# A change to a kernel

A Trainium2 kernel in Tile. Each change is traced through the code before it is run; then its result is given, and at the end why.

## The inputs

From the reference program:

~~~python
D_MODEL = 1024
BATCH = 1
SEQ = 1024
DEPTH = 1
RET_HEADS = 4
RET_DK = 256
RET_DV = 512
RET_CHUNK = 128
RET_QK_W = RET_HEADS * RET_DK
RET_V_W = RET_HEADS * RET_DV
ATT_GROUPS = ((128, 1), (512, 4), (2048, 16))
N_ATT_GROUPS = len(ATT_GROUPS)
ATT_HEADS_PER_GROUP = 4
ATT_HEAD_DIM = 128
ATT_GROUP_W = ATT_HEADS_PER_GROUP * ATT_HEAD_DIM
N_ATT_HEADS = N_ATT_GROUPS * ATT_HEADS_PER_GROUP
REL_BUCKETS = 32
REL_MAX_DIST = 2048
D_FF = 4 * D_MODEL
N_BRANCHES = 2
RMS_EPS = 1e-6
GN_EPS = 1e-5
ROPE_BASE = 10000.0
IN_SIZES = ([RET_QK_W, RET_QK_W, RET_V_W, RET_V_W]
            + [ATT_GROUP_W] * (3 * N_ATT_GROUPS)
            + [D_MODEL] * N_BRANCHES)
IN_COLS = sum(IN_SIZES)
IN_OFFSETS = [sum(IN_SIZES[:i + 1]) for i in range(len(IN_SIZES) - 1)]
kernel_name = "hybrid_retention_dilated_attn_block"
_drawn_inputs = setup_inputs
def setup_inputs(seed: int = 0) -> dict:
    key = jax.random.key(seed)
    ks = jax.random.split(key, 18)
    nrm = jax.random.normal
    f32 = jnp.float32
    return {
        "x": nrm(ks[0], (BATCH, SEQ, D_MODEL), f32),
        "c": nrm(ks[1], (BATCH, D_MODEL), f32),
        "w_ada": nrm(ks[2], (DEPTH, D_MODEL, 6 * D_MODEL), f32) * D_MODEL ** -0.5,
        "b_ada": nrm(ks[3], (DEPTH, 6 * D_MODEL), f32) * 0.02,
        "norm1_g": 1.0 + 0.02 * nrm(ks[4], (DEPTH, D_MODEL), f32),
        "w_in": nrm(ks[5], (DEPTH, D_MODEL, IN_COLS), f32) * D_MODEL ** -0.5,
        "rel_bias": nrm(ks[6], (REL_BUCKETS, N_ATT_HEADS), f32) * 0.5,
        "ret_gn_g": 1.0 + 0.02 * nrm(ks[7], (DEPTH, RET_V_W), f32),
        "ret_gn_b": 0.02 * nrm(ks[8], (DEPTH, RET_V_W), f32),
        "w_ret_out": nrm(ks[9], (DEPTH, RET_V_W, D_MODEL), f32) * RET_V_W ** -0.5,
        "w_att_out": nrm(ks[10], (DEPTH, ATT_GROUP_W, D_MODEL), f32) * ATT_GROUP_W ** -0.5,
        "w_o": nrm(ks[11], (DEPTH, D_MODEL, D_MODEL), f32) * D_MODEL ** -0.5,
        "norm2_g": 1.0 + 0.02 * nrm(ks[12], (DEPTH, D_MODEL), f32),
        "w_ff1": nrm(ks[13], (DEPTH, D_MODEL, D_FF), f32) * D_MODEL ** -0.5,
        "w_ff2": nrm(ks[14], (DEPTH, D_FF, D_MODEL), f32) * D_FF ** -0.5,
        "norm_f_g": 1.0 + 0.02 * nrm(ks[15], (D_MODEL,), f32),
    }
def setup_inputs(seed=0):
    import zlib
    import numpy as np
    out = dict(_drawn_inputs(seed))
    spreads = {}
    factors = {'norm1_g': 5.291,
     'ret_gn_g': 21.418,
     'ret_gn_b': 21.525,
     'norm2_g': 13.749,
     'norm_f_g': 21.063,
     'rel_bias': 14.762}
    for name, (base, spread) in spreads.items():
        noise = np.random.default_rng([zlib.crc32(name.encode()), seed]).standard_normal(out[name].shape)
        drawn = base * np.exp(spread * noise) if base else spread * noise
        out[name] = __import__('jax').numpy.asarray(drawn.astype(out[name].dtype))
    for name, factor in factors.items():
        out[name] = (out[name] * factor).astype(out[name].dtype)
    return out
~~~

## The kernel

This version passes the check below. Parts that the changes do not touch are left out, as marked.

~~~python
import math
from contextlib import ExitStack
import numpy as np
import concourse.bass as bass
import concourse.tile as tile
from concourse import mybir
from concourse._compat import with_exitstack
F32 = mybir.dt.float32
F32R = mybir.dt.float32r
AF = mybir.ActivationFunctionType
ALU = mybir.AluOpType
AX = mybir.AxisListType
P = 128
D = 1024
S = 1024
NK = D // P
H = 4
C = 128
NC = S // C
DV = 512
DFF = 4096
NEG = -1e30
RMS_EPS = 1e-6
GN_EPS = 1e-5
QSCALE = 128 ** -0.5
GROUPS = ((128, 1), (512, 4), (2048, 16))
GAMMA = [1.0 - 2.0 ** (-5.0 - h) for h in range(H)]
CS_ID = 0
CS_KDEC = 128
CS_QD = 132
CS_QD2 = 136
CS_ONE = 140
CS_MH = 141
CS_W = 149
VC_N1 = 0
VC_N2 = 8
VC_NF = 16
VC_BADA = 24
VC_GNG = 72
VC_GNB = 88
VC_W = 104
class Steps:
    def __init__(self, nc, pool, depth):
        self.nc, self.pool, self.depth = nc, pool, depth
        self.steps = []
    def add(self, body, loads=(), manual=False):
        self.steps.append((list(loads), body, manual))
    def run(self, pre):
        nc = self.nc
        flat = [ld for loads, _, _ in self.steps for ld in loads]
        raws = {}
        state = {"issued": 0, "used": 0, "hold": len(flat)}
        def issue(hold=None):
            state["hold"] = hold or state["hold"]
            while state["issued"] < min(state["hold"], state["used"] + self.depth):
                i = state["issued"]
                raw = self.pool.tile([P, 1024], F32, tag="raw", name=f"raw{i}")
                nc.sync.dma_start(raw, flat[i][0])
                raws[i] = raw
                state["issued"] += 1
        results = [[] for _ in self.steps]
        def prepare(s, room):
            if s >= len(self.steps):
                return
            loads = self.steps[s][0]
            while len(results[s]) < len(loads):
                prep = loads[len(results[s])][1]
                if getattr(prep, "weight", False):
                    if room == 0:
                        return
                    room -= 1
                results[s].append(prep(raws.pop(state["used"])))
                state["used"] += 1
                issue()
        pre(issue, lambda room: prepare(0, room), len(flat))
        for s, (loads, body, manual) in enumerate(self.steps):
            prepare(s, len(loads))
            mine = sum(getattr(p, "weight", False) for _, p in loads)
            args = [r for r in results[s] if r is not None]
            if manual:
                body(lambda room=3 - mine: prepare(s + 1, room), *args)
            else:
                prepare(s + 1, 3 - max(mine, 1))
                body(*args)
@with_exitstack
def block_kernel(ctx, tc, io, stop=None, dbg=None):
    nc = tc.nc
    ctx.enter_context(tc.manual_schedule())
    def fv(t):
        return t.bitcast(F32)
    dram = ctx.enter_context(tc.tile_pool(name="dram", bufs=1, space=bass.MemoryType.DRAM))
    cst = ctx.enter_context(tc.tile_pool(name="cst", bufs=1))
    wraw = ctx.enter_context(tc.tile_pool(name="wraw", bufs=3))
    whl = ctx.enter_context(tc.tile_pool(name="whl", bufs=3))
    psum = ctx.enter_context(tc.tile_pool(name="psum", bufs=2, space=bass.MemoryType.PSUM))
    def ps_mm(name):
        return psum.tile([P, 2, 512], F32, tag="mm", bufs=2, name=name)
    def ps_s(name, shape=(P, 512)):
        return psum.tile(list(shape), F32, tag="s", bufs=4, name=name)
    vec = cst.tile([P, VC_W], F32, name="vec")
    ct = cst.tile([P, CS_W], F32, name="ct")
    mods = cst.tile([P, 48], F32, name="mods")
    a1 = cst.tile([P, NK], F32, name="a1")
    a2 = cst.tile([P, NK], F32, name="a2")
    ident = ct[:, CS_ID:CS_ID + P]
    ones = ct[:, CS_ONE:CS_ONE + 1]
    mhalf = ct[:, CS_MH:CS_MH + 8]
    SH1, SC1, G1, SH2, SC2, G2 = (8 * i for i in range(6))
    steps = Steps(nc, wraw, 3)
    def split_w(raw):
        hi = whl.tile([P, 1024], F32R, tag="wh", name=raw.name + "h")
        lo = whl.tile([P, 1024], F32R, tag="wl", name=raw.name + "l")
        nc.scalar.copy(hi, raw)
        nc.vector.tensor_sub(lo, raw, fv(hi))
        return hi, lo
    split_w.weight = True
    def mm3(outs, w, xs, first, last):
        wh, wl = w
        for o, (xh, xl) in zip(outs, xs):
            nc.tensor.matmul(o, wl, xh, start=first, stop=False)
        for o, (xh, xl) in zip(outs, xs):
            nc.tensor.matmul(o, wh, xl, start=False, stop=False)
        for o, (xh, xl) in zip(outs, xs):
            nc.tensor.matmul(o, wh, xh, start=False, stop=last)
    def wk(w, k):
        return w[0][:, k * P:(k + 1) * P], w[1][:, k * P:(k + 1) * P]
    r0 = ExitStack()
    right0 = r0.enter_context(tc.tile_pool(name="right0", bufs=1, side="right"))
    cb = right0.tile([P, 1024], F32, name="cb")
    hpool_ctx = ExitStack()
    hpool = hpool_ctx.enter_context(tc.tile_pool(name="hpool", bufs=1))
    hh = [hpool.tile([P, S], F32R, name=f"hh{k}") for k in range(NK)]
    hl = [hpool.tile([P, S], F32R, name=f"hl{k}") for k in range(NK)]
    def halves(h, l):
        return [(h[:, :512], l[:, :512]), (h[:, 512:], l[:, 512:])]
    hx = [halves(hh[k], hl[k]) for k in range(NK)]
    decay = right0.tile([P, H * C], F32, name="decay")
    cs = right0.tile([P, 2, S], F32, name="cossin")
    st_ctx = ExitStack()
    spool = st_ctx.enter_context(tc.tile_pool(name="spool", bufs=1))
    xt = [spool.tile([P, S], F32, name=f"xt{k}") for k in range(NK)]
    rb1 = spool.tile([P, S], F32, name="rb1")
    bias_d = [[dram.tile([P, 384], F32, name=f"biasd{g}_{a}") for a in range(4)] for g in range(3)]
    early = []
    def early_mod():
        i = len(early)
        if i < 16:
            t = spool.tile([P, 1024], F32, tag="em", bufs=9, name=f"em{i}")
            nc.sync.dma_start(t, io["w_ada"][(SC1, SH1)[i % 2] + i // 2])
            early.append(t)
    def rstd_rows(acc, name, pool):
        nb = acc.shape[1] // P
        ss = ps_s(name + "ss")
        for b in range(nb):
            nc.tensor.matmul(ss[:, b:b + 1], acc[:, b * P:(b + 1) * P], ones, start=True, stop=True)
        rs = pool.tile([P, 8], F32, tag="rs", bufs=2, name=name + "rs")
        nc.vector.tensor_scalar(rs[:, :nb], ss[:, :nb], 1.0 / D, RMS_EPS, op0=ALU.mult, op1=ALU.add)
        nc.gpsimd.tensor_tensor(rs[:, :nb], rs[:, :nb], mhalf[:, :nb], op=ALU.pow)
        return rs
    def rstd_bcast(rs, b0, nb, name):
        rb = ps_s(name + "rb")
        for b in range(nb):
            nc.tensor.matmul(rb[:, b * P:(b + 1) * P], rs[:, b0 + b:b0 + b + 1].to_broadcast([P, P]),
                             ident, start=True, stop=True)
        return rb[:, :nb * P]
    bs1 = spool.tile([P, NK], F32, name="bs1")
    rel = spool.tile([P, 12], F32, name="rel")
    onehot = spool.tile([P, 3 * 384], F32, name="onehot")
    rows = spool.tile([P, 12, 384], F32, name="rows")
    crow = spool.tile([P, S], F32, tag="sq", bufs=2, name="crow")[:1]
    orow = spool.tile([P, S], F32, tag="sq", bufs=2, name="orow")[:1, :P]
    acc1 = spool.tile([P, S], F32, name="acc1")
    first = {}
    def startup(issue, prepare, n_loads):
        first["release"] = lambda: issue(n_loads)
        nc.vector.memset(rel, 0.0)
        nc.vector.memset(rel[32:33], 1.0)
        nc.vector.memset(orow, 1.0)
        nc.gpsimd.memset(onehot, 0.0)
        nc.sync.dma_start(crow, io["c"])
        nc.sync.dma_start(rel[:32], io["rel_bias"])
        for k in range(NK):
            nc.sync.dma_start(xt[k], io["xT"][k])
            if k == 2:
                nc.sync.dma_start(onehot[:33], io["onehot"])
        nc.sync.dma_start(ct, io["cst"])
        issue(1)
        early_mod()
        early_mod()
        nc.sync.dma_start(vec, io["vec"])
        issue(2)
        early_mod()
        early_mod()
        issue(3)
        for _ in range(5):
            early_mod()
        pc = ps_mm("pc")
        for j in range(2):
            nc.tensor.matmul(pc[:, j, :], orow, crow[:, j * 512:(j + 1) * 512], start=True, stop=True)
        nc.scalar.activation(cb, pc.rearrange("p a b -> p (a b)"), AF.Silu)
        for k in range(NK):
            for j in ((slice(0, S),) if k < NK - 1 else (slice(0, 512), slice(512, S))):
                if k == 0:
                    nc.scalar.activation(acc1, xt[k], AF.Square)
                else:
                    sq = spool.tile([P, S], F32, tag="sq", bufs=2, name=f"sq{k}")
                    nc.scalar.activation(sq[:, j], xt[k][:, j], AF.Square)
                    nc.vector.tensor_add(acc1[:, j], acc1[:, j], sq[:, j])
            copies, products = (((), ()), ((), ()), ((), (0, 1, 2)), ((0,), (3,)), ((1, 2), (4, 5)),
                                ((3, 4), (6, 7)), ((5, 6), (8,)), ((7, 8), (9,)))[k]
            for i in copies:
                bias_copy(i)
            for i in products:
                bias_row(i)
        rs = [rstd_rows(acc1[:, j * 512:(j + 1) * 512], f"n1{j}", spool) for j in range(2)]
        bias_copy(9)
        prepare(1)
        mod1(0)
        nc.vector.tensor_scalar_add(bs1, vec[:, VC_BADA + SC1:VC_BADA + SC1 + NK], 1.0)
        prepare(1)
        mod1_mul(1)
        for j in range(2):
            nc.scalar.copy(rb1[:, j * 512:(j + 1) * 512], rstd_bcast(rs[j], 0, 4, f"n1{j}"))
        for i in (10, 11):
            bias_row(i)
        h1_scale(0)
        first["low"]()
        h1_low(0)
        mod1_sum(1)
    def bias_row(i):
        first[i] = ps_s(f"pb{i}")
        nc.tensor.matmul(first[i][:, :384], rel[:, i:i + 1].to_broadcast([P, P]),
                         onehot[:, (i // 4) * 384:(i // 4 + 1) * 384], start=True, stop=True)
    def bias_copy(i):
        nc.scalar.copy(rows[:, i, :], first.pop(i)[:, :384])
    def mod1_mul(k):
        for i in (SC1 + k, SH1 + k) if k < NK else ():
            t = early[2 * k + (i < SC1)]
            if k == 0 or i >= SC1 and k not in (3, 5, 7):
                nc.vector.scalar_tensor_tensor(t, t, 1.0, cb, op0=ALU.mult, op1=ALU.mult, accum_out=mods[:, i:i + 1])
            else:
                nc.gpsimd.tensor_mul(t, t, cb)
                first["sum", k] = first.get(("sum", k), []) + [(t, i)]
    def mod1_sum(k, n=2):
        while n > 0 and first.get(("sum", k)):
            n -= 1
            t, i = first["sum", k].pop(0)
            nc.scalar.activation(t, t, AF.Identity, accum_out=mods[:, i:i + 1])
    def mod1(k):
        mod1_mul(k)
        mod1_sum(k)
    def mod_prep(i):
        def prep(raw):
            nc.vector.scalar_tensor_tensor(raw, raw, 1.0, cb, op0=ALU.mult, op1=ALU.mult,
                                           accum_out=mods[:, i:i + 1])
            nc.vector.tensor_add(mods[:, i:i + 1], mods[:, i:i + 1], vec[:, VC_BADA + i:VC_BADA + i + 1])
        return prep
    def mod_load(i):
        return io["w_ada"][i], mod_prep(i)
    def h1_scale(k):
        sh = mods[:, SH1 + k:SH1 + k + 1]
        nc.vector.tensor_add(sh, sh, vec[:, VC_BADA + SH1 + k:VC_BADA + SH1 + k + 1])
        nc.vector.scalar_tensor_tensor(a1[:, k:k + 1], mods[:, SC1 + k:SC1 + k + 1], bs1[:, k:k + 1],
                                       vec[:, VC_N1 + k:VC_N1 + k + 1], op0=ALU.add, op1=ALU.mult)
        t = xt[k]
        nc.vector.scalar_tensor_tensor(t, t, a1[:, k:k + 1], rb1, op0=ALU.mult, op1=ALU.mult)
        nc.scalar.activation(hh[k], t, AF.Identity, bias=sh)
    def h1_low(k):
        nc.vector.scalar_tensor_tensor(hl[k], xt[k], mods[:, SH1 + k:SH1 + k + 1], fv(hh[k]),
                                       op0=ALU.add, op1=ALU.subtract)
    def proj_mm(ps, w, ks=range(NK)):
        outs = ps if isinstance(ps, list) else [ps[:, 0, :], ps[:, 1, :]]
        for k in ks:
            mm3(outs, wk(w, k), hx[k], k == 0, k == NK - 1)
    def proj_gen(ps, w):
        for k in range(NK):
            proj_mm(ps, w, [k])
            yield
    def at(gen, n, call):
        for i, _ in enumerate(gen):
            if i == n:
                call()
            yield
    def drain(gen):
        for _ in gen:
            pass
    def weave(main, n, fill, m, lag=0, rest=True):
        done = 0
        for i, _ in enumerate(main):
            while i >= lag and done * (n - lag) < (i + 1 - lag) * m:
                next(fill, None)
                done += 1
        if rest:
            drain(fill)
    ret_ctx = ExitStack()
    R = {}
    def open_ret():
        st_ctx.close()
        R["p"] = ret_ctx.enter_context(tc.tile_pool(name="ret", bufs=1, reuse_waits="tile"))
        R["state"] = R["p"].tile([P, 2, DV], F32, name="state")
        R["sh"] = R["p"].tile([P, 2, DV], F32R, name="stateh")
        R["sl"] = R["p"].tile([P, 2, DV], F32R, name="statel")
    def etile(name, dt=F32):
        return R["p"].tile([P, 1024], dt, tag="E", bufs=8, name=name)
    def vtile(name, dt=F32):
        return R["p"].tile([P, 1024], dt, tag="V", bufs=8, name=name)
    u_d = [dram.tile([P, S], F32, name=f"u{i}") for i in range(16)]
    hd = {}
    def new_head(h):
        hd.clear()
        hd["qk"] = R["p"].tile([P, 4, S], F32, tag="qk", name=f"qk{h}")
    def flat(ps):
        return ps.rearrange("p a b -> p (a b)")
    def rot1(h, i, ps, t=slice(0, S)):
        qk = hd["qk"]
        v = flat(ps) if t == slice(0, S) else ps
        nc.vector.tensor_mul(qk[:, 2 * i, t], v, cs[:, 0, t])
        nc.vector.tensor_mul(qk[:, 2 * i + 1, t], v, cs[:, 1, t])
    def rot2(h, i, ps):
        qk = hd["qk"]
        t3, t4 = vtile(f"t3_{h}{i}"), vtile(f"t4_{h}{i}")
        nc.vector.tensor_mul(t3, flat(ps), cs[:, 1, :])
        nc.vector.tensor_mul(t4, flat(ps), cs[:, 0, :])
        nc.gpsimd.tensor_sub(qk[:, 2 * i, :], qk[:, 2 * i, :], t3)
        nc.gpsimd.tensor_add(qk[:, 2 * i + 1, :], qk[:, 2 * i + 1, :], t4)
    def wv_prep(raw):
        hi, lo = etile(raw.name + "vh", F32R), etile(raw.name + "vl", F32R)
        nc.scalar.copy(hi, raw)
        nc.vector.tensor_sub(lo, raw, fv(hi))
        return hi, lo
    def jit_qk(h, c):
        p = R["p"]
        src = hd["qk"][:, :, c * C:(c + 1) * C]
        t = p.tile([P, 2, 4, C], F32R, tag="j", bufs=2, name=f"j{h}{c}")
        nc.scalar.copy(t[:, 0], src)
        nc.gpsimd.tensor_sub(t[:, 1], src, fv(t[:, 0]))
        hd["j", c] = t
    def s_kt(h, c):
# ... lines 339 to 341 left out
        for i in range(2):
            nc.tensor.matmul(ps[:, :2 * C], t[:, 0, 2 + i, :], t[:, :, i, :], start=i == 0, stop=False,
                             skip_group_check=True)
            nc.tensor.matmul(ps[:, :C], t[:, 1, 2 + i, :], t[:, 0, i, :], start=False, stop=i == 1,
                             skip_group_check=True)
        pk = ps_s(f"kT{h}{c}", (P, 2, P)) if c < NC - 1 else None
        if pk is not None:
            for i in range(2):
                nc.tensor.transpose(pk[:, i, :], hd["qk"][:, 2 + i, c * C:(c + 1) * C], ident)
        sm = p.tile([P, C], F32, tag="sm", bufs=1, name=f"sm{h}{c}")
        smh = p.tile([P, C], F32R, tag="smh", bufs=2, name=f"smh{h}{c}")
        sml = p.tile([P, C], F32R, tag="sml", bufs=2, name=f"sml{h}{c}")
# ... lines 354 to 359 left out
        if pk is not None:
            kd = ct[:, CS_KDEC + h:CS_KDEC + h + 1]
            kh = p.tile([P, 2, P], F32R, tag="kh", bufs=1, name=f"kh{h}{c}")
            kl = p.tile([P, 2, P], F32R, tag="kl", bufs=1, name=f"kl{h}{c}")
# ... lines 364 to 366 left out
    def v_proj(h, wv):
# ... lines 368 to 374 left out
        for c in range(NC):
            ps = ps_s(f"v{h}{c}")
            tok = slice(c * C, (c + 1) * C)
            for k in range(NK):
                w = wv[k // 2]
                ws = slice((k % 2) * 512, (k % 2) * 512 + 512)
                nc.tensor.matmul(ps, hl[k][:, tok], w[0][:, ws], start=k == 0, stop=False)
                nc.tensor.matmul(ps, hh[k][:, tok], w[1][:, ws], start=False, stop=False)
                nc.tensor.matmul(ps, hh[k][:, tok], w[0][:, ws], start=False, stop=k == NK - 1)
            nc.scalar.copy(vh[c], ps)
            nc.vector.tensor_sub(vl[c], ps, fv(vh[c]))
# ... lines 386 to 389 left out
        hd["on"] = [etile(f"on{h}{e}") for e in range(4)]
    def on_T(h, c):
        po = ps_s(f"oT{h}{c}", (P, 4, P))
        on = hd["o", c]
        for e in range(4):
            nc.tensor.transpose(po[:, e, :], on[:, e * P:(e + 1) * P], ident)
        for e in range(4):
            nc.scalar.copy(hd["on"][e][:, c * C:(c + 1) * C], po[:, e, :])
    def u_final(h):
        for e in range(4):
            i = h * 4 + e
            t = hd["on"][e]
            nc.scalar.activation(t, t, AF.Identity, scale=vec[:, VC_GNG + i:VC_GNG + i + 1],
                                 bias=vec[:, VC_GNB + i:VC_GNB + i + 1])
            (nc.gpsimd if e % 2 == 0 else nc.vector).tensor_mul(t, t, hd["srg"][e])
            nc.sync.dma_start(u_d[i], t)
    def chunk(h, c, ahead, w=None):
# ... lines 407 to 416 left out
        if c < NC - 1:
            kh, kl = hd["k", c]
            for i in range(2):
                kv = ps_s(f"kv{h}{c}{i}")
                mm3([kv], (kh[:, i, :], kl[:, i, :]), [(vh, vl)], True, True)
                kvs.append(kv)
        proj_mm(hd["rgp"], hd["rgw"], ks[:2])
# ... lines 424 to 433 left out
        if c > 0:
            t = hd["j", c]
            for i in range(2):
                mm3([po], (t[:, 0, i, :], t[:, 1, i, :]), [(sh[:, i, :], sl[:, i, :])], i == 0, False)
        mm3([po], hd["s", c], [(vh, vl)], c == 0, True)
        if c < NC - 1:
            for i in range(2):
# ... lines 441 to 447 left out
        bn = p.tile([P, 6], F32, tag="bn", bufs=2, name=f"bn{h}{c}")
        ba = p.tile([P, 2], F32, tag="ba", bufs=2, name=f"ba{h}{c}")
        gr = p.tile([P, 1], F32, tag="gr", bufs=2, name=f"gr{h}{c}")
# ... lines 451 to 455 left out
        on = p.tile([P, DV], F32, tag="on", bufs=1, name=f"onm{h}{c}")
# ... lines 457 to 460 left out
    def head_tail(h):
        on_T(h, NC - 1)
        u_final(h)
    def wsplit(ap):
        return ap, split_w
# ... lines 466 to 508 left out
    def early_split(raw):
        hi = whl.tile([P, 1024], F32R, tag="wh", name=raw.name + "h")
        lo = whl.tile([P, 1024], F32R, tag="wl", name=raw.name + "l")
        nc.scalar.copy(hi, raw)
        first["w"] = hi, lo
        first["low"] = lambda: nc.vector.tensor_sub(lo, raw, fv(hi))
        return hi, lo
    early_split.weight = True
    def step_third(w):
        open_ret()
        new_head(0)
        rot1(0, 0, first["ps"][0])
        rot2(0, 0, first["ps"][1])
        for j, ps in enumerate(first["ps"][2]):
            rot1(0, 1, ps, slice(512 * j, 512 * j + 512))
    steps.add(step_first, [wsplit(io["w_rq"][0]), (io["w_rq"][1], early_split)], manual=True)
    steps.add(step_third, [(io["w_rk"][0], early_split)])
    def qk_step(h, which, i):
        def body(w):
            ps = ps_mm(f"qkp{h}{which}{i}")
            if which == 0 and i == 0:
                proj_mm(ps, w, range(0, 4))
                on_T(h - 1, NC - 1)
                proj_mm(ps, w, range(4, 8))
                u_final(h - 1)
                new_head(h)
            else:
                proj_mm(ps, w)
            (rot1, rot2)[i](h, which, ps)
# ... lines 538 to 540 left out
    def run_v(h):
        def body(*ws):
            v_proj(h, ws)
        return body
    for h in range(H):
        for which in range(2):
            for i in range(2):
                if h == 0 and (which, i) != (1, 1):
                    continue
                src = io["w_rq"] if which == 0 else io["w_rk"]
                steps.add(qk_step(h, which, i), [wsplit(src[2 * h + i])])
        steps.add(run_v(h), [(io["w_rv"][4 * h + j], wv_prep) for j in range(4)])
        for c in range(NC):
            steps.add((lambda h, c: lambda ahead, *w: chunk(h, c, ahead, *w))(h, c),
                      ([wsplit(io["w_rg"][4 * h + c // 2])] if c % 2 == 0 else []) + [mod_load(later_mods[8 * h + c])],
                      manual=True)
    A = {}
    att_ctx = ExitStack()
    right_ctx = ExitStack()
    def open_att():
        ret_ctx.close()
        r0.close()
        A["r1"] = right_ctx.enter_context(tc.tile_pool(name="right1", bufs=1, side="right", reuse_waits="tile"))
        A["p"] = att_ctx.enter_context(tc.tile_pool(name="att", bufs=1, reuse_waits="tile"))
    def ring(name, dt=F32R):
        return A["p"].tile([P, 1024], dt, tag="ring", bufs=8, name=name)
    GW = (1920, 1536, 1024)
    def pslice(g, t, blk):
        if g == 0:
            return (t[:, 0:128], 1) if blk == 0 else (t[:, 128 + 256 * (blk - 1):128 + 256 * blk], 2)
        if g == 1:
            r, n = blk // 2, blk % 2
            return (t[:, 384 * r:384 * r + 128], 1) if n == 0 else (t[:, 384 * r + 128:384 * r + 384], 2)
        return t[:, 128 * blk:128 * (blk + 1)], 1
    def tok(g, blk):
        if g == 0:
            return slice(128 * blk, 128 * blk + 128)
        if g == 1:
            r, n = blk // 2, blk % 2
            return slice(512 * n + r, 512 * n + r + 509, 4)
        return slice(blk, blk + 1017, 8)
    def keys(g, blk):
        if g == 0 and blk > 0:
            return slice(128 * (blk - 1), 128 * (blk + 1))
        if g == 1 and blk % 2 == 1:
            return slice(blk // 2, blk // 2 + 1021, 4)
        return tok(g, blk)
    SB = {
# ... lines 589 to 592 left out
    def bias_load(pair):
        bt = A["p"].tile([P, 1280], F32, tag="bias", name=f"bias{pair}")
# ... lines 595 to 606 left out
    def bias_of(g, a, full):
        bt = A["bias"]
        if g < 2:
            b = bt[:, 512 * g + 256 * a:512 * g + 256 * a + 256]
            return b if full else b[:, 128:256]
        return bt[:, 1024 + 128 * a:1024 + 128 * a + 128]
    def att_q(pair, g, a, w, ps, is_q):
        t = "q" if is_q else "k"
        hi, lo = ring(f"{t}h{pair}{g}{a}"), ring(f"{t}l{pair}{g}{a}")
        if is_q:
            nc.scalar.mul(hi, flat(ps), QSCALE)
            nc.vector.scalar_tensor_tensor(lo, flat(ps), QSCALE, fv(hi), op0=ALU.mult, op1=ALU.subtract)
        else:
            nc.scalar.copy(hi, flat(ps))
            nc.vector.tensor_sub(lo, flat(ps), fv(hi))
        A[t, g, a] = (hi, lo)
    def scores_gen(pair, g, a):
        p = A["p"]
        (qh, ql), (kh, kl) = A["q", g, a], A["k", g, a]
        t = p.tile([P, GW[g]], F32, tag=f"P{g}", bufs=2, name=f"P{pair}{g}{a}")
        A["P", g, a] = t
        for bank in SB[g]:
# ... lines 629 to 631 left out
            for blk in bank:
                n = pslice(g, t, blk)[1] * 128
                mm3([ps[:, col:col + n]], (qh[:, tok(g, blk)], ql[:, tok(g, blk)]),
                    [(kh[:, keys(g, blk)], kl[:, keys(g, blk)])], True, True)
                cols.append((col, n))
                col += n
            n = cols[0][1]
            if all(x[1] == n for x in cols):
                if g == 0:
                    b0 = bank[0]
                    out = t[:, 128 + 256 * (b0 - 1):128 + 256 * (b0 + 1)].rearrange("p (b x) -> p b x", b=2)
                elif g == 1:
                    r0_, o = bank[0] // 2, 128 * (bank[0] % 2)
                    out = t.rearrange("p (r x) -> p r x", r=4)[:, r0_:r0_ + len(bank), o:o + n]
                else:
                    out = t[:, 128 * bank[0]:128 * (bank[0] + 4)].rearrange("p (b x) -> p b x", b=4)
                nb = len(bank)
                nc.vector.tensor_add(out, ps[:, :col].rearrange("p (b x) -> p b x", b=nb),
                                     bias_of(g, a, n == 256)[:, None, :].to_broadcast([P, nb, n]))
# ... lines 651 to 654 left out
    def scores_end(pair, g, a):
        p, t, st = A["p"], A["P", g, a], A["st"]
        if g == 0:
            nc.vector.reduce_max(st[:, g, 0:1, a], t[:, 0:128], axis=AX.X)
            nc.vector.reduce_max(st[:, g, 1:8, a], t[:, 128:].rearrange("p (b x) -> p b x", b=7), axis=AX.X)
        elif g == 1:
            tv = t.rearrange("p (r x) -> p r x", r=4)
            sv = st[:, g].rearrange("p (r n) x -> p r n x", n=2)
# ... lines 663 to 666 left out
        ng = p.tile([P, 8], F32, tag="ng", bufs=2, name=f"ng{pair}{g}{a}")
# ... lines 668 to 671 left out
    def v_half(pair, g, j, w):
        ps = ps_mm(f"va{pair}{g}{j}")
        A["vps", g, j] = ps
        for half in range(2):
            for b in range(4):
                tk = tok(g, 4 * j + b)
                o = ps[:, b // 2, (b % 2) * 256:(b % 2) * 256 + 256]
                for k in range(4 * half, 4 * half + 4):
                    ws = slice((k % 4) * 256, (k % 4) * 256 + 256)
                    wh, wl = w[half][0][:, ws], w[half][1][:, ws]
                    nc.tensor.matmul(o, hl[k][:, tk], wh, start=k == 0 and b % 2 == 0, stop=False, skip_group_check=True)
                    nc.tensor.matmul(o, hh[k][:, tk], wl, start=False, stop=False, skip_group_check=True)
                    nc.tensor.matmul(o, hh[k][:, tk], wh, start=False, stop=k == NK - 1, skip_group_check=True)
                yield
    def v_out(pair, g, j):
        if g == 0:
            hi, lo = (A["r1"].tile([P, S], F32R, tag="att", bufs=8, name=f"{n}{pair}{g}{j}") for n in ("vh", "vl"))
        else:
            hi, lo = ring(f"vh{pair}{g}{j}"), ring(f"vl{pair}{g}{j}")
        ps = A["vps", g, j]
        for i in range(2):
            cs = slice(512 * i, 512 * i + 512)
            nc.scalar.copy(hi[:, cs], ps[:, i, :])
            nc.vector.tensor_sub(lo[:, cs], ps[:, i, :], fv(hi[:, cs]))
        A["v", g, j] = (hi, lo)
    def vblk(g, blk, a, i):
        t = A["v", g, blk // 4][i]
        o = (blk % 4) * 256 + a * 128
        return t[:, o:o + 128]
    def natural(t, g, x):
        if g == 0:
            ap = [[x, P], [P * x, 8], [1, x]]
        elif g == 1:
            ap = [[4 * x, P], [x, 4], [512 * x, 2], [1, x]]
        else:
            ap = [[8 * x, P], [x, 8], [1, x]]
        return bass.AP(tensor=t.tensor, offset=t.offset, ap=ap)
    def blocks(t, g):
        return t.rearrange("p (r n) x -> p r n x", n=2) if g == 1 else t
    def stats_out(pair, g):
        if g == 1:
            A["stn"] = A["p"].tile([P, 3, 8, 4], F32, tag="stn", name=f"stn{pair}")
        d = dram.tile([S, 4], F32, name=f"std{pair}{g}")
        nc.sync.dma_start(natural(d, g, 4), blocks(A["st"][:, g], g))
        nc.sync.dma_start(A["stn"][:, g], natural(d, 0, 4))
    def weights(pair):
        p, st = A["p"], A["st"]
        stn = [st[:, 0], A["stn"][:, 1], A["stn"][:, 2]]
        mx = p.tile([P, 8, 2], F32, tag="mx", name=f"mx{pair}")
        wt = p.tile([P, 3, 8, 2], F32, tag="wt", name=f"wt{pair}")
        pr = p.tile([P, 3, 8, 2], F32, tag="pr", name=f"pr{pair}")
        sm = p.tile([P, 8, 2], F32, tag="ssum", name=f"ssum{pair}")
        wg = p.tile([P, 2, 8, 2], F32, tag="wg", name=f"wg{pair}")
# ... lines 725 to 737 left out
        for g in (1, 2):
            d = dram.tile([S, 2], F32, name=f"wtd{pair}{g}")
# ... lines 740 to 742 left out
    def pscale(g, a):
        t, w = A["P", g, a], A["w", g]
        for blk in range(8):
            v = pslice(g, t, blk)[0]
            if a == 0:
                nc.vector.tensor_scalar_mul(v, v, w[:, blk, a:a + 1])
            else:
                nc.scalar.mul(v, v, w[:, blk, a:a + 1])
        A["scaled", g, a] = True
    PT = {
        0: [[(0, 0, 0), (1, 0, 0), (1, 1, 1), (2, 0, 1)], [(2, 1, 2), (3, 0, 2), (3, 1, 3), (4, 0, 3)],
# ... lines 754 to 757 left out
    def pv_tr(pair, g, a, bank):
        p, t = A["p"], A["P", g, a]
        pt = ps_s(f"pt{pair}{g}{a}{bank[0]}")
        for i, (q, half, k) in enumerate(bank):
            nc.tensor.transpose(pt[:, i * 128:(i + 1) * 128], pslice(g, t, q)[0][:, half * 128:half * 128 + 128], ident)
        n = len(bank) * 128
        ph = p.tile([P, 512], F32R, tag="pth", bufs=3, name=f"pth{pair}{g}{a}{bank[0]}")
        pl = p.tile([P, 512], F32R, tag="ptl", bufs=3, name=f"ptl{pair}{g}{a}{bank[0]}")
        nc.scalar.copy(ph[:, :n], pt[:, :n])
        nc.vector.tensor_sub(pl[:, :n], pt[:, :n], fv(ph[:, :n]))
        return ph, pl
    def pv_mm(g, a, bank, pt, acc, seen):
# ... lines 770 to 776 left out
        for i, q, k, n in runs:
# ... lines 778 to 782 left out
            seen.add(bk)
            nc.tensor.matmul(o, v[1], ph[:, cs], start=first, stop=False, skip_group_check=True)
            nc.tensor.matmul(o, v[0], pl[:, cs], start=False, stop=False, skip_group_check=True)
            nc.tensor.matmul(o, v[0], ph[:, cs], start=False, stop=True, skip_group_check=True)
    def pv_end(pair, g, a, acc):
        f = flat(acc)
# ... lines 789 to 795 left out
        if g == 2:
            h = 2 * pair + a
            ah = A["r1"].tile([P, S], F32R, tag="att", bufs=8, name=f"ah{h}")
            al = A["r1"].tile([P, S], F32R, tag="att", bufs=8, name=f"al{h}")
# ... lines 800 to 802 left out
    def pv(pair, *groups):
# ... lines 804 to 806 left out
        def mm(g, a, bank, pt):
            if (g, a) not in accs:
                accs[g, a] = (ps_mm(f"pv{pair}{g}{a}"), set())
            pv_mm(g, a, bank, pt, *accs[g, a])
            if bank is PT[g][-1]:
                pv_end(pair, g, a, accs[g, a][0])
                return True
            return False
        for g in groups:
            for a in range(2):
                assert ("scaled", g, a) in A
                del A["scaled", g, a]
        for item in items:
            queue.append((*item, pv_tr(pair, *item)))
            yield item is items[2]
            if len(queue) == 3:
                yield mm(*queue.pop(0))
        for item in queue:
            yield mm(*item)
    def weave_pv(main, n, pair, *groups):
        parts, waits = sum(4 * len(PT[g]) for g in groups), 2 * len(groups) + 1
        heavy = max(1.0, (parts - waits) / max(1, n - waits))
        total = parts + waits * (heavy - 1)
        done = share = 0
        for wait in pv(pair, *groups):
            share += heavy if wait else 1
            while done * total < share * n:
                next(main, None)
                done += 1
        drain(main)
    combos = [(g, a) for g in range(3) for a in range(2)]
    def att_step(pair, i, is_q):
        g, a = combos[i]
        def body(*args):
            w = args[-1]
            ps = ps_mm(f"aq{pair}{i}{is_q}")
            gen = proj_gen(ps, w)
            if i == 0 and pair == 0 and is_q:
                for _ in range(4):
                    next(gen)
                on_T(H - 1, NC - 1)
                drain(gen)
                u_final(H - 1)
                open_att()
            elif i == 0 and pair == 1:
                gg = 1 if is_q else 2
                weave_pv(at(gen, 5, args[0]), NK - 1, 0, gg)
            elif i > 0 and is_q:
                last = combos[i - 1]
                weave(gen, NK, scores_gen(pair, *last), len(SB[last[0]]), lag=2)
            else:
                drain(gen)
            if i == 0 and is_q:
                A["st"] = A["p"].tile([P, 3, 8, 4], F32, tag="st", name=f"st{pair}")
                bias_load(pair)
            if i > 0 and not is_q:
                scores_end(pair, *combos[i - 1])
                if combos[i - 1] == (1, 1):
                    stats_out(pair, 1)
            att_q(pair, g, a, w, ps, is_q)
        return body
    def v_step(pair, g):
        def body(ahead, w0, w1):
            w = (w0, w1)
            h0, h1 = v_half(pair, g, 0, w), v_half(pair, g, 1, w)
            h1 = at(h1, 4, lambda: ahead(1))
            if g < 2:
                ahead(1)
            if g == 0:
                weave(h0, 8, scores_gen(pair, *combos[-1]), len(SB[2]), lag=4)
                scores_end(pair, *combos[-1])
                stats_out(pair, 2)
                v_out(pair, g, 0)
                drain(h1)
            elif g == 1:
                drain(at(h0, 5, lambda: weights(pair)))
                v_out(pair, g, 0)
                drain(h1)
                for a in range(2):
                    pscale(0, a)
            else:
                def both():
                    yield from h0
                    v_out(pair, g, 0)
                    for _ in range(4):
                        yield
                    yield from h1
                main = both()
                for i in range(4):
                    main = at(main, 12 + i, (lambda i: lambda: pscale(1 + i // 2, i % 2))(i))
                for _ in range(3):
                    next(main)
                weave_pv(main, 16, pair, 0)
            v_out(pair, g, 1)
        return body
    for pair in range(2):
        for i, (g, a) in enumerate(combos):
            for is_q, src in ((True, io["w_aq"]), (False, io["w_ak"])):
                steps.add(att_step(pair, i, is_q), [wsplit(src[g * 4 + 2 * pair + a])], manual=i == 0 and pair == 1)
        for g in range(3):
            j = (g * 2 + pair) * 2
            steps.add(v_step(pair, g), [wsplit(io["w_av"][j]), wsplit(io["w_av"][j + 1])], manual=True)
    G = {}
    gate_ctx = ExitStack()
    mh_ctx = ExitStack()
    def gate_step(b, i):
        def body(*args):
            w = args[-1]
            ps = ps_mm(f"gate{b}{i}")
            if b == 0 and i == 0:
                weave_pv(at(proj_gen(ps, w), 5, args[0]), NK - 1, 1, 1, 2)
                att_ctx.close()
                G["p"] = gate_ctx.enter_context(
                    tc.tile_pool(name="gates", bufs=1, side="right", reuse_waits="tile"))
            else:
                proj_mm(ps, w)
            t = G["p"].tile([P, S], F32, tag=f"g{b}", bufs=8, name=f"g{b}{i}")
            nc.scalar.activation(t, flat(ps), AF.Sigmoid)
            G[b, i] = t
            if b == 1 and i == 7:
                open_mh()
        return body
    for b in range(2):
        for i in range(8):
            steps.add(gate_step(b, i), [wsplit(io["w_gate"][8 * b + i])], manual=b == 0 and i == 0)
    def open_mh():
        hpool_ctx.close()
        G["mh"] = mh_ctx.enter_context(tc.tile_pool(name="mh", bufs=1, reuse_waits="tile"))
        nc.vector.scalar_tensor_tensor(a2, mods[:, SC2:SC2 + NK], 1.0, vec[:, VC_N2:VC_N2 + NK],
                                       op0=ALU.add, op1=ALU.mult)
        G["mp"] = mh_ctx.enter_context(tc.tile_pool(name="mp", bufs=1, reuse_waits="tile"))
    def mh(name):
        return G["mh"].tile([P, 512], F32R, tag="mh", bufs=32, name=name)
    def u_prep(h, e):
        def prep(raw):
            if h % 2 == 0:
                r = []
                for j in range(2):
                    s = raw[:, 512 * j:512 * j + 512]
                    hi, lo = mh(f"uh{h}{e}{j}"), mh(f"ul{h}{e}{j}")
                    nc.scalar.copy(hi, s)
                    nc.vector.tensor_sub(lo, s, fv(hi))
                    r.append((hi, lo))
            else:
                hi = A["r1"].tile([P, S], F32R, tag="att", bufs=8, name=f"uh{h}{e}")
                lo = A["r1"].tile([P, S], F32R, tag="att", bufs=8, name=f"ul{h}{e}")
                nc.scalar.copy(hi, raw)
                nc.vector.tensor_sub(lo, raw, fv(hi))
                r = halves(hi, lo)
            G["u", h, e] = r
        return prep
    def k4_mm(ps, w, f, xs):
        for k in range(4):
            mm3([ps[:, 0, :], ps[:, 1, :]], wk(w, 4 * f + k), xs[k], k == 0, k == 3)
    def att_out_step(j):
        def body(w):
            xs = [halves(*A["att", h]) for h in range(4)]
            for f in range(2):
                ps = ps_mm(f"ao{j}{f}")
                k4_mm(ps, w, f, xs)
                m = G[1, 2 * j + f]
                nc.vector.tensor_mul(m, m, flat(ps))
        return body
    def ret_out_step(h, j):
        def body(w):
            xs = [G["u", h, e] for e in range(4)]
            for f in range(2):
                i = 2 * j + f
                ps = ps_mm(f"ro{h}{j}{f}")
                k4_mm(ps, w, f, xs)
                m, sg = G[1, i], G[0, i]
                t = G["mp"].tile([P, S], F32, tag="rl", bufs=2, name=f"rt{h}{i}")
                nc.vector.tensor_mul(t, flat(ps), sg)
                (nc.vector if h == H - 1 else nc.gpsimd).tensor_add(m, m, t)
                if h == H - 1:
                    r = []
                    for hf in range(2):
                        s = m[:, 512 * hf:512 * hf + 512]
                        hi, lo = mh(f"mh{i}{hf}"), mh(f"ml{i}{hf}")
                        nc.scalar.copy(hi, s)
                        nc.vector.tensor_sub(lo, s, fv(hi))
                        r.append((hi, lo))
                    G["m", i] = r
            if h == H - 1 and j > 0:
                x1_load(2 * j - 2)
                x1_load(2 * j - 1)
        return body
    behind = []
    for j in range(4):
        steps.add(att_out_step(j), [wsplit(io["w_att_out"][j])] + behind)
        behind = [(u_d[j], u_prep(0, j))]
    for h in range(H):
        for j in range(4):
            steps.add(ret_out_step(h, j), [wsplit(io["w_ret_out"][4 * h + j])] + behind)
            behind = [(u_d[4 * (h + 1) + j], u_prep(h + 1, j))] if h + 1 < H else []
    def x1_load(f):
        t = G["p"].tile([P, S], F32, tag="g0", bufs=8, name=f"x1_{f}")
        nc.sync.dma_start(t, io["xT"][f])
        G["x1", f] = t
    def norm_acc(x, f, key, pool):
        n = x.shape[1]
        if f == 0:
            acc = pool.tile([P, 512], F32, tag="nacc", bufs=2, name=f"acc{key}")[:, :n]
            nc.scalar.activation(acc, x, AF.Square)
            G["acc", key] = acc
        else:
            sq = pool.tile([P, 512], F32, tag="nsq", bufs=2, name=f"sq{key}{f}")[:, :n]
            nc.scalar.activation(sq, x, AF.Square)
            (nc.vector if f == 7 else nc.gpsimd).tensor_add(G["acc", key], G["acc", key], sq)
    def wo_step(hf, f):
        def body(w):
            if hf == 0 and f == 0:
                x1_load(6)
                x1_load(7)
            hs = slice(512 * hf, 512 * hf + 512)
            ps = ps_s(f"wo{hf}{f}")
            for k in range(NK):
                mm3([ps], wk(w, k), [G["m", k][hf]], k == 0, k == NK - 1)
            if hf == 1 and f == 2:
                G["rs"] = rstd_rows(G["acc", "n20"], "n20", G["mp"])
            if hf == 1 and f == 3:
                G["rb"] = rstd_bcast(G["rs"], 0, 4, "n20")
            x = G["x1", f][:, hs]
            nc.vector.scalar_tensor_tensor(x, ps, mods[:, G1 + f:G1 + f + 1], x, op0=ALU.mult, op1=ALU.add)
            norm_acc(x, f, f"n2{hf}", G["mp"])
            if hf == 1 and f >= 3:
                h2_tiles(0, ((0, 1), (2, 3), (4, 5), (6,), (7,))[f - 3])
        return body
    def h2_tiles(hf, ks):
        hs = slice(512 * hf, 512 * hf + 512)
        def low():
            k, t, hi, lo = G.pop("h2low")
            nc.vector.scalar_tensor_tensor(lo, t, mods[:, SH2 + k:SH2 + k + 1], fv(hi), op0=ALU.add, op1=ALU.subtract)
        for k in ks:
            t = G["mp"].tile([P, 512], F32, tag="h2t", bufs=2, name=f"h2t{hf}{k}")
# ... lines 1042 to 1050 left out
    for hf in range(2):
        for f in range(8):
            steps.add(wo_step(hf, f), [wsplit(io["w_o"][f])])
    M = {}
    def relu2(ps, dst, name):
        n = dst[0].shape[1]
        r = G["mp"].tile([P, 1024], F32, tag="rl", bufs=2, name=name)
        v = r[:, :n]
        nc.scalar.activation(v, ps, AF.Relu)
        nc.gpsimd.tensor_mul(v, v, v)
        nc.scalar.copy(dst[0], v)
        nc.vector.tensor_sub(dst[1], v, fv(dst[0]))
    def a_tile(t):
        pool, tag = ((A["r1"], "att"), (G["p"], "g1"))[t % 2]
        hi = pool.tile([P, S], F32R, tag=tag, bufs=8, name=f"a{t}h")
        lo = pool.tile([P, S], F32R, tag=tag, bufs=8, name=f"a{t}l")
        M["a", t] = (hi, lo)
        return hi, lo
    def ff1_half(t, hf, w):
        ps = ps_s(f"f1{t}{hf}")
        for k in range(NK):
            mm3([ps], wk(w, k), [G["h2", hf, k]], k == 0, k == NK - 1)
        hs = slice(512 * hf, 512 * hf + 512)
        hi, lo = M["a", t]
        relu2(ps, (hi[:, hs], lo[:, hs]), f"rl{t}{hf}")
# ... lines 1076 to 1093 left out
    def ff1(t):
        def body(w):
            ps = ps_mm(f"f1{t}")
            for k in range(NK):
                mm3([ps[:, 0, :], ps[:, 1, :]], wk(w, k), [G["h2", 0, k], G["h2", 1, k]], k == 0, k == NK - 1)
            relu2(flat(ps), a_tile(t), f"rl{t}")
        return body
    def ff2(c, j):
        def body(w):
            xs = [halves(*M["a", 4 * c + k]) for k in range(4)]
            for f in range(2):
                i = 2 * j + f
                ps = ps_mm(f"f2{c}{i}")
                k4_mm(ps, w, f, xs)
                x = G["x1", i]
                nc.vector.scalar_tensor_tensor(x, flat(ps), mods[:, G2 + i:G2 + i + 1], x, op0=ALU.mult, op1=ALU.add)
        return body
    RUNS = ((0, 512), (512, 256), (768, 256))
    WL = {}
    def last_prep(j):
        def prep(raw):
            for f in range(2):
                src = raw[:, 512 * f:512 * f + 512]
                hi, lo = mh(f"wlh{j}{f}"), mh(f"wll{j}{f}")
                nc.scalar.copy(hi, src)
                nc.vector.tensor_sub(lo, src, fv(hi))
                WL[2 * j + f] = (hi, lo)
        return prep
# ... lines 1122 to 1124 left out
        def body():
            for i in (2 * j, 2 * j + 1):
                ps = ps_s(f"f2l{r}{i}")[:, :n]
                for k in range(4):
                    hi, lo = M["a", nff - 4 + k]
                    mm3([ps], wk(WL[i], k), [(hi[:, hs], lo[:, hs])], k == 0, k == 3)
                x = G["x1", i][:, hs]
                nc.vector.scalar_tensor_tensor(x, ps, mods[:, G2 + i:G2 + i + 1], x, op0=ALU.mult, op1=ALU.add)
                norm_acc(x, i, f"nf{r}", G["mp"])
            if r > 0 and j == 0:
                fin_rows(r - 1)
            if r > 0 and j == 1:
                fin_bcast(r - 1)
                fin_out(r - 1, (0, 1))
            if r > 0 and j == 2:
                fin_out(r - 1, (2, 3, 4, 5) if r == 2 else (2, 3, 4))
            if r == 1 and j == 3:
                fin_out(r - 1, (5,))
            if r == 2 and j == 0:
                fin_out(0, (6, 7))
            if r == 2 and j == 3:
                fin_rows(2)
                fin_out(1, (6, 7))
                fin_bcast(2)
                fin_out(2, range(8))
        return body
    def fin_rows(r):
        G["rs", r] = rstd_rows(G["acc", f"nf{r}"], f"nf{r}", G["mp"])
    def fin_bcast(r):
        G["rb", r] = rstd_bcast(G["rs", r], 0, RUNS[r][1] // P, f"nf{r}")
    def fin_out(r, tiles):
        t0, n = RUNS[r]
        hs = slice(t0, t0 + n)
        for i in tiles:
            if i % 2 == 0:
                G["fo", r] = staging(r, i)
            o = G["fo", r]
            nc.vector.scalar_tensor_tensor(o[:, i % 2, :], G["x1", i][:, hs], vec[:, VC_NF + i:VC_NF + i + 1],
                                           G["rb", r], op0=ALU.mult, op1=ALU.mult)
            if i % 2 == 1:
                nc.sync.dma_start(io["out"][i - 1:i + 1].rearrange("f p t -> p f t")[:, :, hs], o)
    def staging(r, i):
        n = RUNS[r][1]
        if n == 512:
            t = G["mp"].tile([P, 1024], F32, tag="rl", bufs=2, name=f"out{r}{i}")
        else:
            t = G["mh"].tile([P, 512], F32, tag="mh", bufs=32, name=f"out{r}{i}")
        return t.rearrange("p (f t) -> p f t", f=2)
    nff = DFF // P
    steps.add(ff1_first, [wsplit(io["w_ff1"][t]) for t in range(3)], manual=True)
    steps.add(ff1(3), [wsplit(io["w_ff1"][3])])
    for c in range(7):
        seq = [(1, 4), (2, 0), (2, 1), (2, 2), (2, 3), (1, 5), (1, 6), (1, 7)]
        if c == 6:
            seq = [(1, 4), (2, 0), (2, 1), (1, 5), (1, 6), (1, 7), (2, 2), (2, 3)]
        for kind, i in seq:
            if kind == 1:
                steps.add(ff1(4 * c + i), [wsplit(io["w_ff1"][4 * c + i])])
            else:
                steps.add(ff2(c, i), [wsplit(io["w_ff2"][4 * c + i])])
    for r in range(3):
        for j in range(4):
            steps.add(ff2_last(r, j), [(io["w_ff2"][28 + j], last_prep(j))] if r == 0 else [])
    steps.run(startup)
    mh_ctx.close()
    gate_ctx.close()
    right_ctx.close()
def _cols(w):
    k, n = w.shape
    return np.ascontiguousarray(w.reshape(k // P, P, n // P, P).transpose(2, 1, 0, 3)).reshape(n // P, P, -1)
def _k4(w):
    k = w.shape[0]
    t = w.reshape(k // 512, 4, P, 4, 2, P).transpose(0, 3, 2, 4, 1, 5)
    return np.ascontiguousarray(t).reshape(k // 512 * 4, P, 1024)
def _vcols(w, width):
    n = w.shape[1] // width
    kk = 1024 // width
    t = w.reshape(NK // kk, kk, P, n, width).transpose(3, 0, 2, 1, 4)
    return np.ascontiguousarray(t).reshape(n * (NK // kk), P, 1024)
def _vec(v):
    return np.asarray(v).reshape(-1, P).T
# ... lines 1206 to 1224 left out
    def bucket(d):
        large = 16 + (np.log(np.maximum(d, 1).astype(f) / f(16)) / f(math.log(2048 / 16)) * f(16)).astype(np.int32)
        return np.where(d < 16, d, np.minimum(large, 31))
# ... lines 1228 to 1238 left out
def pack(x, c, w_ada, b_ada, norm1_g, w_in, rel_bias, ret_gn_g, ret_gn_b,
         w_ret_out, w_att_out, w_o, norm2_g, w_ff1, w_ff2, norm_f_g):
    A = np.asarray
# ... lines 1242 to 1267 left out
def kernel(**inputs):
    import concourse.bacc as _bacc
    from concourse.bass_utils import run_bass_kernel_spmd as _run
    packed = pack(**inputs)
    nc = _bacc.Bacc("TRN2", target_bir_lowering=False, num_devices=1, dynamic_dma_scratch_size=1024)
    arrays, io = {}, {}
    for name, a in packed.items():
        arrays[f"in_{name}_dram"] = a
        io[name] = nc.dram_tensor(f"in_{name}_dram", a.shape, mybir.dt.from_np(a.dtype), kind="ExternalInput").ap()
    io["out"] = nc.dram_tensor("out_0_dram", (NK, P, S), F32, kind="ExternalOutput").ap()
    with tile.TileContext(nc) as tc:
        block_kernel(tc, io)
    r = _run(nc, [arrays], core_ids=[0])
    out = r.results[0]["out_0_dram"].reshape(D, S)
    return np.ascontiguousarray(out.T).reshape(1, S, D)
~~~

## The check

Each version is built for the chip and then run in the instruction-level simulator with its race detector on. The run must end, and the outputs must be finite and agree with the reference within bounds. A version can fail by a data race, a semaphore race, a deadlock, NaN or inf, wrong values, a read of memory that it has not written, or a refusal by the build. The simulator fills memory that was never written with NaN and refuses most reads of bytes that still belong to an earlier tile. Tile gives a tile its slot at its first write; tiles of one tag take their slots in the order in which the code first writes them, while other ready work may be reordered; a deadlock over slots is found when the kernel is built.

## Change 1, to the kernel above

~~~diff
--- before.py
+++ after.py
@@ -59,7 +59,9 @@
                 raws[i] = raw
                 state["issued"] += 1
         results = [[] for _ in self.steps]
-        def prepare(s, room):
+        def weights_of(s):
+            return sum(getattr(p, "weight", False) for _, p in self.steps[s][0])
+        def prepare(s, room, only=False):
             if s >= len(self.steps):
                 return
             loads = self.steps[s][0]
@@ -69,18 +71,22 @@
                     if room == 0:
                         return
                     room -= 1
+                elif only:
+                    return
                 results[s].append(prep(raws.pop(state["used"])))
                 state["used"] += 1
                 issue()
         pre(issue, lambda room: prepare(0, room), len(flat))
         for s, (loads, body, manual) in enumerate(self.steps):
             prepare(s, len(loads))
-            mine = sum(getattr(p, "weight", False) for _, p in loads)
+            mine = weights_of(s)
             args = [r for r in results[s] if r is not None]
             if manual:
                 body(lambda room=3 - mine: prepare(s + 1, room), *args)
             else:
                 prepare(s + 1, 3 - max(mine, 1))
+                if s + 2 < len(self.steps) and len(results[s + 1]) == len(self.steps[s + 1][0]):
+                    prepare(s + 2, 3 - max(mine, 1) - weights_of(s + 1), True)
                 body(*args)
 @with_exitstack
 def block_kernel(ctx, tc, io, stop=None, dbg=None):
~~~

### Trace

1. Hunks.
 - Hunk 1 adds `weights_of(s)` and gives `prepare` a flag `only`.
 - Hunk 2 makes `prepare` return at the first load that is no weight when `only` is set, renames the sum behind `mine`, and, for non-manual steps, adds `prepare(s + 2, 3 - max(mine, 1) - weights_of(s + 1), True)` before `body`. It touches tags `wh` and `wl` (`whl`, `bufs=3`), tag `raw` (3 slots), and the emission point of the `split_w` instructions.

2. Is the flat load order kept? `results[s].append(prep(raws.pop(state["used"])))` takes loads by number. The new call runs only if `len(results[s + 1]) == len(self.steps[s + 1][0])`, so load numbers stay consecutive. `issue()` follows each increment of `used`, so up to three raws are outstanding and the key is present. The raw slot's readers are emitted before the next `dma_start` into it. This closes.

3. Are the new operands legal? Only existing `split_w` calls and the raw loads that `issue()` starts after them move: ScalarE copy and VectorE subtract, SBUF to SBUF, fp32 into F32R. No PSUM bank or semaphore is named. The moved read is of a raw already loaded under the same name.

4. Early trip: step_third has `mine` = 1, and the next step, qk_step(0,1,1), has one weight. Step s+2 is run_v, whose first load is `wv_prep`, without `weight`; `only` returns at once. At qk_step(0,1,1), run_v is complete (8 `E` tiles, as before) and s+2 is chunk 0 with room 3-1-0 = 2: its gate weight is split, then the mod load returns. At run_v, `prepare(s + 1, 2)` finishes only the mod load. Two weights are live, so this fits.

5. Middle trip: at att_step(pair,5,True), the live weights are its own and the k weight; room for v_step(pair,0) is 3-1-1 = 1, so one of its two is split. At att_step(pair,5,False), `prepare(s + 1, 2)` adds the second. Live: 1 + 2 = 3, and the slot taken belonged to the q weight, whose matmuls stand in a body already emitted. The new call for v_step(pair,1) has room 3-1-2 = 0 and returns. This fits.

6. Step 5 shows that `prepare(s + 1, 3 - max(mine, 1))` counts room only for loads not yet prepared. Weights already split two steps ahead are not subtracted. Where can that matter? It needs a step with more than two weights: `steps.add(ff1_first, [wsplit(io["w_ff1"][t]) for t in range(3)], manual=True)`.

7. That place by hand.
 - At wo_step(1,6): `mine` = 1, wo_step(1,7) has 1, room for ff1_first is 1; weight a is split. Slots: w16, w17, a.
 - The body of wo_step(1,6) emits the last matmuls on w16.
 - At wo_step(1,7): `mine` = 1, `prepare(s + 1, 2)` finds one result and two loads remaining, with room 2. Weight b takes w16's slot. Weight c is also split: w17, a, b, c are four tiles in `bufs=3`.
 - The body of wo_step(1,7), whose matmuls are the last readers of w17, is emitted after c's first write.
 Before the change the same call split a and b only, and c came at `prepare(s, len(loads))` after that body.

8. Can c find a slot? a and b are last read in ff1_first, later still. The only candidate is w17, released by matmuls written after c's copy. The kernel runs under `tc.manual_schedule()`, so taken in written order `nc.scalar.copy(hi, raw)` for c waits on a release behind it. If work could pass it, the wo_step(1,7) matmuls need w17 and `G["m", k]`, both written earlier, and a PSUM slot whose readers precede; engine dependencies alone then form no ring. The outcome turns on whether those later matmuls are admitted ahead of c. The printed `room` accounting everywhere keeps the last reads of the evicted weight ahead of a new write, as does `pv` with `if len(queue) == 3`.

9. Remaining places. gate_step(1,7) prepares att_out_step(1)'s weight and stops at `u_prep`; three weights are live. The next iteration runs that `u_prep` at its former step. The ff1 and ff2 steps hold one weight each, so w, next and next-but-one make three. ff2_last uses `last_prep`, where `only` returns. Manual steps skip the new call, and att_step(1,0,True) and gate_step(0,0) follow manual v_steps, so the new call pre-split nothing for them. `ff1_first`, `chunk` and `step_first` have left-out lines; the overflow precedes ff1_first's body.

10. Weighing: bytes, order of raws and operands hold. The one fault is the fourth weight in three slots at wo_step(1,7). Stale data is not expected, since Tile makes the write wait for the release. The likely end is a slot deadlock found at the build; a pass remains possible if the later matmuls may be ordered ahead.

Verdict before the run: it deadlocks (chance of passing: 24 in 100).

### Result

The version deadlocked.

~~~text
DeadlockException: Deadlock detected!
Tile raw187_12449h_12498 (needed by I-12500, InstTensorCopy from kernel.py::119) is waiting for a slot of tag 'wh' of pool 'whl' (bufs=3); all of that tag's slots are held by raw184_12304h_12445, raw185_12355h_12486, raw186_12402h_12492.
Tile raw190_12502 (needed by I-12503, InstDMACopy from kernel.py::58) is waiting for a slot of tag 'raw' of pool 'wraw' (bufs=3); all of that tag's slots are held by raw187_12449, raw188_12490, raw189_12496.
If the tiles on a line above must be live at the same time, raise bufs= for their tag or give some of them another tag.
  line 1284, in kernel: with tile.TileContext(nc) as tc:
~~~

## Trying a fix

Counting the printed `steps.add` loads, 183 is wo_step(1,7)'s weight, 184 to 186 are ff1_first's and 187 is ff1(3)'s. At wo_step(1,7), `prepare(s + 1, 2)` ignores that 184 is already split and splits 185 and 186, completing ff1_first. 183 is no longer a holder, so step 7's extra tile is not the one waiting. The new call then passes 3-1-3 = -1, which `if room == 0` lets through, and 187h is claimed. It waits for ff1_first's matmuls; their `h2` operands for the last tile come from wo_step(1,7)'s body, likely through ScalarE work behind the blocked copy. raw190 only follows. Repair: subtract weights already prepared, restoring 186's old place, and stop at any room not positive.

~~~diff
--- before.py
+++ after.py
@@ -60,6 +60,6 @@
                 state["issued"] += 1
         results = [[] for _ in self.steps]
-        def weights_of(s):
-            return sum(getattr(p, "weight", False) for _, p in self.steps[s][0])
+        def weights_of(s, n=None):
+            return sum(getattr(p, "weight", False) for _, p in self.steps[s][0][:n])
         def prepare(s, room, only=False):
             if s >= len(self.steps):
@@ -69,5 +69,5 @@
                 prep = loads[len(results[s])][1]
                 if getattr(prep, "weight", False):
-                    if room == 0:
+                    if room <= 0:
                         return
                     room -= 1
@@ -85,5 +85,6 @@
                 body(lambda room=3 - mine: prepare(s + 1, room), *args)
             else:
-                prepare(s + 1, 3 - max(mine, 1))
+                if s + 1 < len(self.steps):
+                    prepare(s + 1, 3 - max(mine, 1) - weights_of(s + 1, len(results[s + 1])))
                 if s + 2 < len(self.steps) and len(results[s + 1]) == len(self.steps[s + 1][0]):
                     prepare(s + 2, 3 - max(mine, 1) - weights_of(s + 1), True)
~~~

At wo_step(1,7) the room becomes 3-1-1 = 1: 185 is split, 186 waits for ff1_first's own `prepare`, and the incomplete step keeps 187 out. The v_step case still gets its second weight with room 1, and loads that are no weights still pass. Single-weight steps hold at most three. The remaining risk lies in left-out `ahead` calls of manual steps and in ScalarE copies now waiting on the previous step's matmuls; both look harmless. Chance of passing: 88 in 100.

The patched version passed the check.

The run confirms the two room corrections together, in the simulator and not on a chip; neither was tested alone. The patch cures the fault for the check. It gives up the early split of raw186, which returns to `ff1_first`'s own `prepare`, and that of raw187, the tile that could get no slot; everywhere else in the printed steps the look-ahead by two steps stays. With the subtraction in place, the printed steps show no negative room, so `room <= 0` is a safeguard. The `h2` ring's ScalarE part was a guess at left-out lines.

## Why change 1 failed

The rule comes from the code and the message: under `tc.manual_schedule()`, a tile's first write must not precede, on its engine, work that the release of the slot it needs depends on. Before the change, `prepare` never looked two steps ahead of a non-manual step, so `ff1(3)`'s weight could not be split there, and raw186 was split at `prepare(s, len(loads))` in `ff1_first`'s own turn.

On a chip. The build stops while the instructions are being ordered, so no program exists and nothing reaches a chip.

The trace in hindsight. The outcome was reached by a wrong cause. Steps 6 to 8 found the right place, wo_step(1,7), and the real miscount of weights already split, but stopped at the first call and never evaluated the added one there.

Step 10 is false: "The one fault is the fourth weight in three slots". That fourth weight is among the holders; the tile refused is a fifth.

Step 8's doubt is settled: the fourth weight obtained a slot, so the wo_step(1,7) matmuls on w17 were admitted ahead of it. Its remark that those matmuls form no ring was correct; step 10 kept it only as a possible way to pass and still blamed that tile. The patched version has neither the fourth weight nor the fifth at this place.

To carry over. When a prefetch budget is computed by subtraction, evaluate it for every call that reaches or looks past the step that takes the most tiles of the tag, and check whether the guard stops a negative value or only zero. Then compare the slots held with `bufs` for every tile the calls admit, and for each tile beyond `bufs` ask whether the release it waits for can come without work queued behind its write. Here the first such tile got its slot and the second did not.
